# A change to a kernel

A Trainium2 kernel in raw Bass. Each change is traced through the code before it is run; then its result is given, and at the end why.

## The inputs

From the reference program:

~~~python
D_MODEL = 2048
BATCH = 1
SEQ = 256
DEPTH = 2
N_A_LAYERS = DEPTH // 2
N_B_LAYERS = DEPTH - N_A_LAYERS
Q_BLOCK = 128
ROPE_THETA = 10000.0
NORM_EPS = 1e-6
MLA_HEADS = 12
MLA_NOPE_DIM = 128
MLA_ROPE_DIM = 64
MLA_V_DIM = 128
Q_LORA_RANK = 512
KV_LORA_RANK = 512
DIFF_HEADS = 6
DIFF_HEAD_DIM = 128
DIFF_V_DIM = 2 * DIFF_HEAD_DIM
MEM_TOKENS = 256
MEM_HEADS = 4
MEM_HEAD_DIM = 128
D_FF = 5632
CONV_WIDTH = 3
A_IN_WIDTH = Q_LORA_RANK + KV_LORA_RANK + MLA_ROPE_DIM + MEM_HEADS * MEM_HEAD_DIM
B_IN_WIDTH = DIFF_HEADS * 2 * DIFF_HEAD_DIM + MEM_HEADS * MEM_HEAD_DIM
A_OUT_WIDTH = MLA_HEADS * MLA_V_DIM + MEM_HEADS * MEM_HEAD_DIM
B_OUT_WIDTH = DIFF_HEADS * DIFF_V_DIM + MEM_HEADS * MEM_HEAD_DIM
SHARED_KV_WIDTH = DIFF_HEADS * (2 * DIFF_HEAD_DIM + DIFF_V_DIM)
kernel_name = 'hybrid_mla_diffattn_yoco_convffn'
~~~

The reference program's inputs, by name, type and shape:

~~~text
x: float32 [1, 256, 2048]
mem: float32 [1, 256, 2048]
positions: int32 [1, 256]
a_attn_norm_pre: float32 [1, 2048]
a_w_in: float32 [1, 2048, 1600]
a_q_norm: float32 [1, 512]
a_w_uq: float32 [1, 512, 2304]
a_kv_norm: float32 [1, 512]
a_w_ukv: float32 [1, 512, 3072]
a_mem_norm: float32 [1, 2048]
a_w_mem_kv: float32 [1, 2048, 1024]
a_w_o: float32 [1, 2048, 2048]
a_attn_norm_post: float32 [1, 2048]
shared_kv_norm: float32 [2048]
shared_w_kv: float32 [2048, 3072]
b_attn_norm_pre: float32 [1, 2048]
b_w_in: float32 [1, 2048, 2048]
b_lambda_q1: float32 [1, 128]
b_lambda_k1: float32 [1, 128]
b_lambda_q2: float32 [1, 128]
b_lambda_k2: float32 [1, 128]
b_subln: float32 [1, 256]
b_mem_norm: float32 [1, 2048]
b_w_mem_kv: float32 [1, 2048, 1024]
b_w_o: float32 [1, 2048, 2048]
b_attn_norm_post: float32 [1, 2048]
ffn_norm_pre: float32 [2, 2048]
ffn_w_in: float32 [2, 2048, 11264]
ffn_conv_w: float32 [2, 3, 11264]
ffn_conv_b: float32 [2, 11264]
ffn_w_out: float32 [2, 5632, 2048]
ffn_norm_post: float32 [2, 2048]
~~~

## The kernel

This version passes the check below. Parts that the changes do not touch are left out, as marked.

~~~python
import math
from contextlib import ExitStack
import numpy as np
import concourse.bass as bass
from concourse import mybir
P = 128
F32 = mybir.dt.float32
F32R = mybir.dt.float32r
BF16 = mybir.dt.bfloat16
I32 = mybir.dt.int32
ALU = mybir.AluOpType
ACT = mybir.ActivationFunctionType
AX = mybir.AxisListType.X
S = 256
M = 256
TT = S // P
D = 2048
KC = D // P
AH, NOPE, RD = 12, 128, 64
# ... lines 20 to 27 left out
SCALE_A = float(NOPE + RD) ** -0.5
SCALE_B = float(HD) ** -0.5
NEG = -3.0e38
R = 4
# ... lines 32 to 59 left out
T_QPE, T_FFN0, T_KB, T_QB, T_FFN1 = 8, 11, 12, 13, 17
# ... lines 61 to 86 left out
PT_BANK_B, OUT_BANK_B = 4, 6
FREE_B = (5, 7)
def groups_before(phase, kind=None):
    return sum(n for k, n in GROUPS[:phase] if kind in (None, k))
def score_bank_a(t, j=0):
# ... lines 92 to 100 left out
def program(nc, x_in, mem_in, positions, inv_freq, w, vec, out):
    with ExitStack() as ctx:
        sem = lambda name: ctx.enter_context(nc.semaphore(name))
        base = 16512
        def at(name, shape, dt, offset):
            return nc.alloc_sbuf_tensor_at(name, shape, dt, offset=base + offset)
        KB = 1024
        X0, XT0, RING0, KVB0, H0, M0 = 0, 16 * KB, 48 * KB, 96 * KB, 104 * KB, 192 * KB
# ... lines 109 to 118 left out
        mT_hi = at("mT_hi", [P, KC, M], F32R, H0)
        mT_lo = at("mT_lo", [P, KC, M], F32R, H0 + 16 * KB)
        mem = at("mem", [P, 2, D], F32, H0 + 64 * KB)
        gain_rows = at("gain_rows", [P, P], F32, H0 + 80 * KB)
        conv_rows = at("conv_rows", [2 * FC, 2, 4, P], F32, H0 + 81 * KB)
        lam_rows = at("lam_rows", [P, 4, P], F32, H0 + 85 * KB)
        freq = at("freq", [P, 96], F32, H0 + 87 * KB)
# ... lines 126 to 128 left out
        latq_hi = at("latq_hi", [P, 4, S], F32R, H0)
        latq_lo = at("latq_lo", [P, 4, S], F32R, H0 + 4 * KB)
        latk_hi = at("latk_hi", [P, 4, S], F32R, H0 + 8 * KB)
        latk_lo = at("latk_lo", [P, 4, S], F32R, H0 + 12 * KB)
        lat = at("lat", [P, 2, TT, LORA], F32, H0 + 16 * KB)
        qnT = at("qnT", [P, AH, S], F32, H0 + 24 * KB)
        kT_a = at("kT_a", [P, AH, S], F32, H0 + 36 * KB)
        v_a = at("v_a", [P, TT, AH, P], F32, H0 + 48 * KB)
# ... lines 137 to 144 stand in the diff
        v_b = at("v_b", [P, TT, BH, VD], F32, H0 + 44 * KB)
        qT_b = at("qT_b", [P, 2 * BH, S], F32, H0 + 56 * KB)
        qmT_b = at("qmT_b", [P, MH, S], F32, H0 + 68 * KB)
        o_nat = at("o_nat", [P, BH, TT, VD], F32, H0 + 72 * KB)
        probs_d = at("probs_d", [P, 2, 2, 512], F32, XT0)
        pT_d = at("pT_d", [P, 2, 512], F32, XT0 + 8 * KB)
        unread_d = at("unread_d", [P, 4, VD], BF16, XT0 + 16 * KB)
        gain_ob = at("gain_ob", [P, D], F32, H0)
        probs = at("probs", [P, 2, 2, 512], F32, H0 + 12 * KB)
        pT = at("pT", [P, 2, 512], F32, H0 + 20 * KB)
        y_o = at("y_o", [P, TT, D], F32, H0 + 24 * KB)
        gain_o = at("gain_o", [P, D], F32, H0 + 80 * KB)
        hT_hi = at("hT_hi", [P, FC, S], F32R, H0)
        hT_lo = at("hT_lo", [P, FC, S], F32R, H0 + 44 * KB)
        u_gate = at("u_gate", [P, 4, S], F32, H0 + 84 * KB)
        u_value = at("u_value", [P, 4, S], F32, H0 + 40 * KB)
# ... lines 161 to 178 left out
        rstd = at("rstd", [P, TT], F32, m + 4544)
        rstd_mem = at("rstd_mem", [P, TT], F32, m + 4576)
        pos_i = at("pos_i", [P, TT], I32, m + 4544)
        pos_f = at("pos_f", [P, TT], F32, m + 4576)
        inv_sum = at("inv_sum", [P, BH, 4], F32, m + 4608)
# ... lines 184 to 189 stand in the diff
                a = a[:, :, 256:384] if rotary else a[:, :, 0:256]
                return a.rearrange("p c (h n) -> p c h n", h=2)
            a = a.rearrange("p c (h n) -> p c h n", h=2)
            return a[:, :, :, P:P + RD] if rotary else a[:, :, :, 0:P]
        def gain_row(s, c):
# ... lines 195 to 199 left out
        ps = ctx.enter_context(nc.psum_tensor("ps", [P, 8, 512], F32))
# ... lines 201 to 222 left out
        tr_ready = sem("tr_ready")
        tr_copied = sem("tr_copied")
# ... lines 225 to 229 left out
        std_ready = sem("std_ready")
        diag_ready = sem("diag_ready")
        x_piece = sem("x_piece")
        rstd_ready = sem("rstd_ready")
# ... lines 234 to 239 stand in the diff
        lam_exp = sem("lam_exp")
        s_ready = sem("s_ready")
        max_ready = sem("max_ready")
        e_ready = sem("e_ready")
# ... lines 244 to 258 left out
        ITEMS_A = []
        for m in range(MH):
            ITEMS_A += [("mem", m)] + [("mla", 3 * m + k) for k in range(3)]
        T0_B = len(ITEMS_A)
        def probs_b(t):
            return (probs_d if t < BH else probs)[:, t % 2]
        def pT_b(t):
            return (pT_d if t < BH else pT)[:, t % 2]
# ... lines 267 to 269 left out
        def _(sp):
            def load(s, src, per=0, i=None, width=1024):
                if s >= R:
                    sp.wait_ge(lo_ready, val(s - R + 1, per, i))
                dst = w_raw[:, s % R, 0:width]
                sp.dma_start(dst.rearrange("p (c n) -> p c n", c=src.shape[1]), src)\
                    .then_inc(w_landed[s % R], 16)
            def tile(s0, name, steps, n0, per=0, i=None, width=512, first=0):
                cols = slice(n0, n0 + width) if i is None else bass.ds(n0, width)
# ... lines 279 to 347 left out
        def _(pool):
# ... lines 349 to 361 left out
            pool.wait_ge(tr_copied, 4)
# ... lines 363 to 366 left out
            for k, (name, dst, step) in enumerate((("ffn_post0", gain_f, OUT0),
# ... lines 368 to 370 left out
                pool.dma_start(dst[:, :], vec[name].partition_broadcast(P)).then_inc(gain_landed, 16)
        @blk.tensor
        def _(pe):
# ... lines 374 to 377 left out
            def product(s0, steps, tile_no, xhi, xlo, parts, width=512, chunks=2, per=0, i=None,
# ... lines 379 to 386 left out
                for k, parts_now in turns:
# ... lines 388 to 395 left out
                    for c in range(chunks):
# ... lines 397 to 401 left out
                        for mode, bank, o0, on, tok, cols in parts_now:
                            dst = ps[:, bank if bank >= 4 else pair + bank, o0:o0 + on]
# ... lines 404 to 414 left out
                            for q, (st, mv) in enumerate(pairs):
                                mm = nc.tensor.matmul(dst, st, mv, start=first and q == 0,
                                                      stop=last and q == len(pairs) - 1,
                                                      skip_group_check=True)
# ... lines 419 to 477 left out
            done = {"C": 0, "N": 0}
            items_done = [0]
            def phase_free():
                if done["N"]:
                    pe.wait_ge(tr_lo, done["N"])
                if done["C"]:
                    pe.wait_ge(tr_copied, done["C"])
# ... lines 485 to 493 left out
            def latent_transpose(src, scaled_no):
                phase_free()
                pe.wait_ge(diag_ready, scaled_no)
                for g in range(2):
                    plain_transpose(src, g, range(TT)).then_inc(tr_ready, 1)
# ... lines 499 to 501 left out
            def token_row(diag_no):
                pe.wait_ge(diag_ready, diag_no)
                pe.wait_ge(consts_ready, 2)
                nc.tensor.matmul(ps[:, 4, 0:S], ones[:, :],
                                 diag[:, :, :].rearrange("p t n -> p (t n)"), start=True,
                                 stop=True, skip_group_check=True).then_inc(tr_ready, 1)
            def rope_transpose(bank, blocks, rope_no):
                pe.wait_ge(rope_ready, rope_no)
                for k, src in enumerate(blocks):
                    mm = nc.tensor.transpose(ps[:, bank, P * k:P * (k + 1)], src, ident[:, :])
                mm.then_inc(tr_ready, 1)
                done["C"] += 1
            rot = scratch[:, 0].rearrange("p a b -> p (a b)")
            def unrotated_transpose(bank, buffer, rows, raw_no):
                pe.wait_ge(raw_ready, raw_no)
                for t in range(TT):
                    mm = nc.tensor.transpose(ps[:, bank, P * t:P * t + rows],
                                             pe_raw[0:rows, buffer, P * t:P * (t + 1)],
                                             ident[0:rows, 0:rows])
                mm.then_inc(unrotated, 1)
            def attend_a():
                items, n = ITEMS_A, len(ITEMS_A)
                phase_free()
                def scores(t):
                    kind, h = items[t]
# ... lines 527 to 531 left out
                    b = score_bank_a(t)
                    for q in range(TT):
                        if kind == "mem":
                            mm = nc.tensor.matmul(ps[:, b, 256 * q:256 * q + M],
                                                  qmT_a[:, h, q * P:(q + 1) * P], kmT_a[:, h, :],
# ... lines 537 to 562 stand in the diff
                    else:
                        nc.tensor.matmul(dst[:, 0:S], v_a[:, 0, h, :], p[:, 0:S], start=True,
                                         stop=False, skip_group_check=True)
                        mm = nc.tensor.matmul(dst[:, P:S], v_a[:, 1, h, :], p[:, 2 * P:3 * P],
                                              start=False, stop=True, skip_group_check=True)
# ... lines 568 to 578 left out
            def causal(bank, q):
                return nc.tensor.matmul(ps[:, bank, P * 2 * q:P * 2 * q + P], ident_b[:, :],
                                        mask_b[:, :], start=False, stop=True,
                                        skip_group_check=True)
            def probs_transpose(kind, src, bank):
                if kind == "mem":
                    moves = [(256 * q + P * k, 256 * k + P * q) for q in range(2) for k in range(2)]
                else:
                    moves = [(0, 0), (P, P), (2 * P, 2 * P)]
                for a, b in moves:
                    mm = nc.tensor.transpose(ps[:, bank, b:b + P], src[:, a:a + P], ident[:, :])
                mm.then_inc(pT_ready, 1)
            def mem_output(dst, vm, h, p):
                for k in range(2):
                    mm = nc.tensor.matmul(dst[:, 0:S], vm[:, k, h, :], p[:, 256 * k:256 * k + S],
                                          start=k == 0, stop=k == 1)
                return mm
            def scores_b(t):
                if t in (1, 3, 4, 8, 9):
                    pe.wait_ge(e_ready, T0_B + (t - 1 if t >= 8 else t))
                if t in (0, 2):
                    pe.wait_ge(pair_act, BQ_T + 2 + t // 2)
                    pe.wait_ge(pair_dve, BQ_T + 2 + t // 2)
                    pe.wait_ge(tr_copied, c1 + 2 + t)
                if t == 4:
                    pe.wait_ge(tr_copied, c1 + 6)
# ... lines 605 to 608 left out
                if t < BH:
                    for j in range(2):
                        g, b = 2 * t + j, score_bank_b(t, j)
                        for q in range(TT):
                            nk = (q + 1) * P
                            nc.tensor.matmul(ps[:, b, P * q:P * q + nk],
                                             qT_b[:, g, q * P:(q + 1) * P], kT_b[:, g, 0:nk],
                                             start=q == 0, stop=False, skip_group_check=True)
                            mm = causal(b, q)
                else:
                    h, b = t - BH, score_bank_b(t, 0)
                    for q in range(TT):
                        mm = nc.tensor.matmul(ps[:, b, 256 * q:256 * q + M],
                                              qmT_b[:, h, q * P:(q + 1) * P], kmT_b[:, h, :],
                                              start=q == 0, stop=True, skip_group_check=True)
                mm.then_inc(s_ready, 1)
            def transposes_b(t):
                pe.wait_ge(p_ready, T0_B + t + 1)
                pe.wait_ge(pT_copied, T0_B + t)
                probs_transpose("diff" if t < BH else "mem", probs_b(t)[:, 0, :], PT_BANK_B)
            def outputs_b(t):
                pe.wait_ge(pT_copied, T0_B + t + 1)
                pe.wait_ge(o_lo, T0_B + t)
                p, dst = pT_b(t), ps[:, OUT_BANK_B, :]
                if t < BH:
                    nc.tensor.matmul(dst[:, 0:VD], p[:, 0:P], v_b[:, 0, t, :], start=True,
# ... lines 635 to 642 left out
            def sub_transpose(h, base_n):
# ... lines 644 to 651 left out
                mm.then_inc(tr_ready, 1)
            def keep_busy(n, bank=WARM_BANK, block=ident_b[:, :]):
                for _ in range(n):
                    nc.tensor.matmul(ps[:, bank, 0:P], block, block, start=True, stop=True,
                                     skip_group_check=True)
# ... lines 657 to 660 left out
            nc.tensor.transpose(ps[:, 3, 0:N_GAIN], gain_rows[0:N_GAIN, :],
                                ident[0:N_GAIN, 0:N_GAIN]).then_inc(tr_ready, 1)
            pe.wait_ge(consts_ready, 1)
            def mem_group(g):
# ... lines 665 to 667 left out
                plain_transpose(mem, g, range(TT)).then_inc(tr_ready, 1)
# ... lines 669 to 674 left out
            def conv_transposes(k):
                if k == DSTEPS // 2:
                    pe.wait_ge(conv_landed, 16)
                    pe.wait_ge(tr_lo, DSTEPS)
                    for layer in range(2):
# ... lines 680 to 683 left out
                        mm.then_inc(tr_ready, 1)
            def first_mem_tile():
                pair, begun = 2 * (MEMA_T % 2), set()
                def terms(k, c, x_part, w_part):
                    w = w_part[:, (MEMA + k) % R, 512 * c:512 * (c + 1)]
                    for mode, bank, o0, on, tok, cols in kv_parts():
                        a = x_part[:, 2 * k + c, tok]
                        st, mv = (a, cols(w)) if mode == "N" else (cols(w), a)
                        mm = nc.tensor.matmul(ps[:, pair + bank, o0:o0 + on], st, mv,
                                              start=bank not in begun, stop=False,
                                              skip_group_check=True)
                        begun.add(bank)
# ... lines 696 to 721 left out
            done["N"], done["C"] = DSTEPS, 4
# ... lines 723 to 727 left out
            def x_group(g):
                if g >= 4:
                    pe.wait_ge(tr_lo, base_n + g - 3)
                x_transpose(g, range(TT)).then_inc(tr_ready, 1)
# ... lines 732 to 735 left out
            kpe_parts = [("halves", 7, 0, 256, every, (lambda a: a[:, LORA:KVW + RD]))]
# ... lines 737 to 743 left out
            for j in range(6):
                product(UQ + j * LSTEPS, LSTEPS, UQ_T + j, latq_hi, latq_lo, uq_parts(), width=384,
                        after=lambda k: k == 0 and j > 0 and
                        unrotated_transpose(7, (j - 1) % 2, P, 1 + j))
                if j == 0:
                    phase_free()
# ... lines 750 to 761 stand in the diff
            def wide_product(s0, t0, steps, xhi, xlo, late=(), first_chunk=0):
                with pe.Fori(0, 2) as i:
                    for j in range(2):
                        product(s0 + j * steps, steps, t0 + j, xhi, xlo, n_parts(),
# ... lines 766 to 768 left out
            def ffn_in(s_in, t_in, pieces, diag_no):
# ... lines 770 to 776 left out
                for g in range(4):
                    if g % 2 == 0:
                        pe.wait_ge(x_piece, pieces + 3 + g // 2)
                    x_transpose(g, [1]).then_inc(tr_ready, 1)
# ... lines 781 to 783 left out
                done["C"] += 1
                tiles = lambda j, **kw: merged_product(s_in + j * DSTEPS, t_in + j, 4 * (j % 2), **kw)
                def between(k):
                    if k == 0:
                        pe.wait_ge(x_piece, pieces + len(FFN_PIECES))
                    if k < 4:
                        x_transpose(4 + k, range(TT)).then_inc(tr_ready, 1)
# ... lines 791 to 795 left out
                pe.wait_ge(tr_copied, done["C"])
# ... lines 797 to 807 left out
            def skv_transposes(k, part):
                if part == 1 and k == FSTEPS - 2:
                    phase_free()
                    pe.wait_ge(x_piece, PIECES_SKV + 1)
                    for g in range(4):
                        x_transpose(g, [0]).then_inc(tr_ready, 1)
# ... lines 814 to 819 left out
            def skv_first_tile():
                release(SKV_T)
                pair, started = 2 * (SKV_T % 2), set()
                def terms(k, t, x_part, w_part):
                    slot = (SKV + k) % R
                    for c in range(2):
                        mm = nc.tensor.matmul(ps[:, pair + t, :], x_part[:, 2 * k + c, tok_t[t]],
                                              w_part[:, slot, 512 * c:512 * (c + 1)],
                                              start=t not in started, stop=False,
                                              skip_group_check=True)
                        started.add(t)
                    return mm
                def x_group(g, tiles):
                    x_transpose(g, tiles).then_inc(tr_ready, 1)
# ... lines 834 to 874 left out
            for j in range(1, BH):
                skv_tile(j)
                if j >= 3:
                    pe.wait_ge(tr_copied, c0 + j - 2)
# ... lines 879 to 882 left out
            def rope_queries(rope_no):
                pe.wait_ge(tr_copied, c1 + 2 * (rope_no - 14))
# ... lines 885 to 889 left out
            pe.wait_ge(tr_copied, c0 + 4)
# ... lines 891 to 969 left out
        def _(act):
# ... lines 971 to 1012 left out
            def split_transposes(chunks, targets, following=None, start=3):
                for g in range(chunks // 2):
                    count["tr"] += 1
                    act.wait_ge(tr_ready, count["tr"])
# ... lines 1017 to 1024 left out
            def copy_transposed(dst, bank):
                count["tr"] += 1
                act.wait_ge(tr_ready, count["tr"])
                nc.scalar.activation(dst, ps[:, bank, 0:dst.free_size()], ACT.Copy)\
                    .then_inc(tr_copied, 1)
# ... lines 1030 to 1034 left out
            act.wait_ge(tr_copied, 1)
            def mem_hi(g):
                count["tr"] += 1
                act.wait_ge(tr_ready, count["tr"])
                nc.scalar.activation(mT_hi[:, 2 * g:2 * g + 2, :].rearrange("p c m -> p (c m)"),
                                     ps[:, 4 + g % 4, :], ACT.Copy).then_inc(tr_hi, 1)
# ... lines 1041 to 1053 left out
            copy_transposed(rstd_row[:, :], 4)
            def kv_epilogue(t, kT, heads, s_end):
                act.wait_ge(step_used, s_end)
                nc.scalar.activation(kT[:, heads, :].rearrange("p h s -> p (h s)"),
                                     ps[:, 2 * (t % 2), :], ACT.Copy).then_inc(pair_act, 1)
            def mem_v_epilogue(t, v, heads, s_end):
                act.wait_ge(step_used, s_end)
                for u in range(2):
                    a = nc.scalar.activation(v[:, u, heads, :].rearrange("p h n -> p (h n)"),
                                             ps[:, 2 * (t % 2) + 1, 256 * u:256 * (u + 1)], ACT.Copy,
# ... lines 1064 to 1067 left out
            mem_v_epilogue(MEMA_T, vm_a, slice(0, 2), MEMA + DSTEPS)
# ... lines 1069 to 1076 left out
            for layer in range(2):
                copy_transposed(conv[:, layer].rearrange("p j c -> p (j c)"), 5 + layer)
            splits_to(MEMB + AHEAD)
            mem_v_epilogue(MEMA_T + 1, vm_a, slice(2, 4), MEMB)
# ... lines 1081 to 1086 left out
            mem_v_epilogue(MEMB_T, vm_b, slice(0, 2), MEMB + DSTEPS)
            split_transposes(KC, [(GAIN_ROWS["a_pre"], xT_hi)], MEMB + DSTEPS + AHEAD, 0)
            splits_to(QLAT + AHEAD)
            mem_v_epilogue(MEMB_T + 1, vm_b, slice(2, 4), QLAT)
            act.wait_ge(rstd_ready, 1)
            def latent_epilogue(k, t, s_end):
                act.wait_ge(step_used, s_end)
                pr = 2 * (t % 2)
                nc.scalar.activation(lat[:, k, 0, :], ps[:, pr, :], ACT.Copy, scale=rstd[:, 0:1])\
# ... lines 1096 to 1100 left out
            def to_turn(dst, src):
                return nc.scalar.activation(dst, src, ACT.Copy).then_inc(raw_ready, 1)
            def raw_epilogue(t, width, s_end):
                act.wait_ge(step_used, s_end)
                pr = 2 * (t % 2)
                for u in range(TT):
                    a = nc.scalar.activation(rawv[:, u, 0:width], ps[:, pr + u, 0:width], ACT.Copy,
# ... lines 1108 to 1115 left out
            split_transposes(4, [(GAIN_ROWS["q_norm"], latq_hi)])
            splits_to(UQ + AHEAD)
            act.wait_ge(step_used, UQ)
            nc.scalar.activation(qmT_a[:, 0:2, :].rearrange("p h s -> p (h s)"),
                                 ps[:, 2 * (QMEM_T % 2), :], ACT.Copy).then_inc(pair_act, 1)
# ... lines 1121 to 1132 stand in the diff
                    act.wait_ge(unrotated, max(j, 1))
                to_turn(pe_raw[:, j % 2, :], ps[:, pr + 1, 0:S])
                nc.scalar.activation(qnT[:, 2 * j:2 * j + 2, :].rearrange("p h s -> p (h s)"),
                                     ps[:, pr, :], ACT.Copy).then_inc(pair_act, 1)
# ... lines 1137 to 1143 stand in the diff
            def exps(t, kind, bank, dst, scale):
                cuts = ((0, 256), (256, 512)) if kind == "mem" else ((0, P), (P, 3 * P))
                for j in range(2 if kind == "diff" else 1):
                    for q, (a, z) in enumerate(cuts):
                        sc = scale if kind != "mem" else rstd_mem[:, q:q + 1]
                        e = nc.scalar.activation(
                            dst[:, j, a:z], ps[:, bank(t, j), a:z], ACT.Exp, scale=sc,
                            bias=stat[:, t % 4, 2 * j + q:2 * j + q + 1],
                            accum_out=sums[:, t % 4, 2 * j + q:2 * j + q + 1])
                e.then_inc(e_ready, 1)
            def attend_a():
                def exps_a(t):
# ... lines 1156 to 1169 stand in the diff
                    act.wait_ge(o_ready, t + 1)
                    ch = h if kind == "mla" else 12 + h
                    nc.scalar.activation(xT_hi[:, ch, :], ps[:, 6 + t % 2, 0:S], ACT.Copy)\
                        .then_inc(o_hi, 1)
                n = len(ITEMS_A)
# ... lines 1175 to 1181 left out
            def exps_b(t):
# ... lines 1183 to 1185 left out
                exps(t, "diff" if t < BH else "mem", score_bank_b, probs_b(t), SCALE_B)
            def copy_pT_b(t):
# ... lines 1188 to 1191 left out
                nc.scalar.activation(pT_b(t)[:, 0:n], ps[:, PT_BANK_B, 0:n], ACT.Copy)\
                    .then_inc(pT_copied, 1)
            def output_b(t):
# ... lines 1195 to 1203 left out
                else:
                    nc.scalar.activation(xT_hi[:, MEM_CHUNK + t - BH, :], src[:, 0:S], ACT.Copy)\
                        .then_inc(o_hi, 1)
            def sub_hi(h):
                count["tr"] += 1
                act.wait_ge(tr_ready, count["tr"])
                for c in range(2):
                    g0 = GAIN_ROWS["subln"] + c
                    a = nc.scalar.activation(xT_hi[:, 2 * h + c, :],
                                             ps[:, FREE_B[h % 2], 256 * c:256 * c + S], ACT.Copy,
# ... lines 1214 to 1238 left out
            def square_x(t, half, pieces):
# ... lines 1240 to 1244 left out
            def hand_over_to_ffn(last_tile, s_in, gain, pieces):
# ... lines 1246 to 1250 left out
                for g in range(DSTEPS):
                    count["tr"] += 1
                    act.wait_ge(tr_ready, count["tr"])
# ... lines 1254 to 1265 left out
            def hand_over_to_skv(last_tile):
                def hi(g, t=None):
                    count["tr"] += 1
                    act.wait_ge(tr_ready, count["tr"])
# ... lines 1270 to 1291 left out
            def ffn_epilogues(layer, s_in, t_in, g_count):
                splits_to(s_in + CUT)
                def correction(i, j):
                    act.wait_ge(step_used, val(s_in + (j + 1) * DSTEPS, 2 * DSTEPS, i))
                    nc.scalar.activation((u_gate, u_value)[j][:, :, :],
                                         ps[:, 4 * j:4 * j + 4, S:2 * S], ACT.Copy).then_inc(pair_act, 1)
# ... lines 1298 to 1310 left out
                def hi_half(i):
                    act.wait_ge(h_ready, val(g_count + 1, 1, i))
                    nc.scalar.activation(hT_hi[:, bass.ds(i * 4, 4), :], scratch[:, 1],
                                         ACT.Copy).then_inc(h_hi, 1)
# ... lines 1315 to 1391 left out
            nc.scalar.activation(qmT_b[:, 0:2, :].rearrange("p h s -> p (h s)"),
                                 ps[:, 2 * ((BQ_T + 3) % 2), :], ACT.Copy).then_inc(pair_act, 1)
# ... lines 1394 to 1424 left out
        def _(dve):
# ... lines 1426 to 1533 left out
            def mem_lo(g):
# ... lines 1535 to 1537 left out
                nc.vector.tensor_tensor(mT_lo[:, ch, :].rearrange("p c m -> p (c m)"),
                                        ps[:, 4 + g % 4, :],
                                        mT_hi[:, ch, :].rearrange("p c m -> p (c m)").bitcast(F32),
                                        ALU.subtract).then_inc(tr_lo, 1)
# ... lines 1542 to 1563 left out
            dve.wait_ge(tr_copied, 1)
# ... lines 1565 to 1579 left out
            dve.wait_ge(tr_copied, 2)
            mem_k_epilogue(MEMA_T, kmT_a, slice(0, 2), MEMA + DSTEPS)
# ... lines 1582 to 1584 left out
            link(nc.vector.tensor_tensor(neglam[:, 0:1], neglam[:, 3:4], neglam[:, 2:3], ALU.subtract))
            link(nc.vector.tensor_scalar_add(neglam[:, 0:1], neglam[:, 0:1], -LAMBDA_INIT))
            mem_k_epilogue(MEMA_T + 1, kmT_a, slice(2, 4), MEMB)
# ... lines 1588 to 1598 left out
            mem_k_epilogue(MEMB_T, kmT_b, slice(0, 2), MEMB + DSTEPS)
            split_transposes(KC, [(GAIN_ROWS["a_pre"], xT_hi, xT_lo)], MEMB + DSTEPS + AHEAD, 0)
            splits_to(QLAT + AHEAD)
            mem_k_epilogue(MEMB_T + 1, kmT_b, slice(2, 4), QLAT)
            raw = scratch[:, 0].rearrange("p a b -> p (a b)")
            tmp = scratch[:, 1].rearrange("p a b -> p (a b)")
            def rotate(semaphore, value, row, width, c0, half, twice=False, src=None):
                dve.wait_ge(semaphore, value)
                v4 = lambda a: a[:, 0:TT * row].rearrange("p (t n) -> p t n", t=TT)[:, :, 0:width]\
                    .rearrange("p t (g d) -> p t g d", d=2 * half)
                xr, tr = v4(raw), v4(tmp)
                xs = xr if src is None else v4(src)
                g = width // (2 * half)
                wide = [P, TT, g, half]
                cos = cosine[:, :, c0:c0 + half].unsqueeze(2).to_broadcast(wide)
                sin = sine[:, :, c0:c0 + half].unsqueeze(2).to_broadcast(wide)
                a, b = (slice(0, half), slice(half, 2 * half))
                d = nc.vector.tensor_tensor(tr[:, :, :, a], xs[:, :, :, b], sin, ALU.mult)
                if not twice:
                    d.then_inc(pair_dve, 1)
                nc.vector.tensor_tensor(tr[:, :, :, b], xs[:, :, :, a], sin, ALU.mult)
                nc.vector.tensor_tensor(xr[:, :, :, a], xs[:, :, :, a], cos, ALU.mult)
                link(nc.vector.tensor_tensor(xr[:, :, :, b], xs[:, :, :, b], cos, ALU.mult))
                nc.vector.tensor_tensor(xr[:, :, :, a], xr[:, :, :, a], tr[:, :, :, a], ALU.subtract)
                d = nc.vector.tensor_tensor(xr[:, :, :, b], xr[:, :, :, b], tr[:, :, :, b], ALU.add)
                if twice:
                    link(d)
                    rows = raw[:, 0:TT * row].rearrange("p (t n) -> p t n", t=TT)
                    d = nc.vector.tensor_copy(rows[:, :, width:2 * width], rows[:, :, 0:width])
# ... lines 1628 to 1630 left out
                nc.vector.tensor_scalar(lat[:, k, 1, :], ps[:, 2 * (t % 2) + 1, :], rstd[:, 1:2], None,
                                        ALU.mult).then_inc(pair_dve, 1)
                scale_latent(k)
            splits_to(KVLAT + AHEAD)
            latent_epilogue(0, QLAT_T, KVLAT)
# ... lines 1636 to 1643 stand in the diff
                                            rstd[:, t:t + 1], None, ALU.mult)
            link(d)
            for t in range(TT):
                d = nc.vector.scalar_tensor_tensor(
                    out=raw[:, P * t:P * t + RD], in0=ps[:, 6, P * t + RD:P * (t + 1)],
                    scalar=rstd[:, t:t + 1], in1=raw[:, P * t:P * t + RD], op0=ALU.mult, op1=ALU.add)
            link(d)
            rotate(unrotated, 1, P, RD, 0, RD // 2, twice=True)
            splits_to(UQ + AHEAD)
            dve.wait_ge(step_used, UQ)
# ... lines 1654 to 1664 stand in the diff
                if kind == "mem":
                    n = 2
                    d = nc.vector.reduce_max(
                        m4[:, 0:2], ps[:, bank(t, 0), :].rearrange("p (q n) -> p q n", q=2), axis=AX)
                else:
                    n = 4 if kind == "diff" else 2
                    for j in range(n // 2):
                        for q, (a, z) in enumerate(((0, P), (P, 3 * P))):
                            d = nc.vector.reduce_max(m4[:, 2 * j + q:2 * j + q + 1],
                                                     ps[:, bank(t, j), a:z], axis=AX)
                link(d)
                if kind == "mem":
# ... lines 1677 to 1682 left out
            def normalise(t, kind, h, p):
                m4 = stat[:, t % 4, :]
                cuts = ((0, 256), (256, 512)) if kind == "mem" else ((0, P), (P, 3 * P))
                if kind == "diff":
                    link(nc.vector.reciprocal(inv_sum[:, h, :], m4[:, 4:8]))
                    link(nc.vector.scalar_tensor_tensor(
                        out=m4[:, 6:8], in0=inv_sum[:, h, 2:4], scalar=neglam[:, 0:1],
                        in1=m4[:, 4:6], op0=ALU.mult, op1=ALU.mult))
                    for q, (a, z) in enumerate(cuts):
                        d = nc.vector.scalar_tensor_tensor(
                            out=p[:, 0, a:z], in0=p[:, 1, a:z], scalar=m4[:, 6 + q:7 + q],
                            in1=p[:, 0, a:z], op0=ALU.mult, op1=ALU.add)
                else:
                    link(nc.vector.reciprocal(m4[:, 4:6], m4[:, 4:6]))
                    for q, (a, z) in enumerate(cuts):
                        d = nc.vector.tensor_scalar(p[:, 0, a:z], p[:, 0, a:z],
                                                    m4[:, 4 + q:5 + q], None, ALU.mult)
                d.then_inc(p_ready, 1)
            def attend_a():
                def output(t):
                    kind, h = ITEMS_A[t]
                    dve.wait_ge(o_hi, t + 1)
                    ch = h if kind == "mla" else 12 + h
                    nc.vector.tensor_tensor(xT_lo[:, ch, :], ps[:, 6 + t % 2, 0:S],
                                            xT_hi[:, ch, :].bitcast(F32), ALU.subtract)\
                        .then_inc(o_lo, 1)
                n = len(ITEMS_A)
                for t in range(n + 3):
                    if t < n:
                        dve.wait_ge(s_ready, t + 1)
# ... lines 1713 to 1719 stand in the diff
                dve.wait_ge(s_ready, T0_B + t + 1)
                maxima(t, "diff" if t < BH else "mem", score_bank_b, SCALE_B)
            def normalise_b(t):
                dve.wait_ge(e_ready, T0_B + t + 1)
                normalise(t, "diff" if t < BH else "mem", t, probs_b(t))
            def output_b(t):
# ... lines 1726 to 1733 left out
                else:
                    ch = MEM_CHUNK + t - BH
                    nc.vector.tensor_tensor(xT_lo[:, ch, :], src[:, 0:S],
                                            xT_hi[:, ch, :].bitcast(F32), ALU.subtract)\
# ... lines 1738 to 1743 left out
            def sub_lo(h):
                count["N"] += 1
                dve.wait_ge(tr_hi, count["N"])
                for c in range(2):
                    g0 = GAIN_ROWS["subln"] + c
                    d = nc.vector.scalar_tensor_tensor(
                        out=xT_lo[:, 2 * h + c, :], in0=ps[:, FREE_B[h % 2], 256 * c:256 * c + S],
                        scalar=gcol[:, g0:g0 + 1], in1=xT_hi[:, 2 * h + c, :].bitcast(F32),
                        op0=ALU.mult, op1=ALU.subtract)
                d.then_inc(tr_lo, 1)
            attend_a()
            def wide_epilogue(s0, t0, steps, y, gain):
                count["gain"] += 1
                end = s0 + 4 * steps
                for j in range(3):
# ... lines 1759 to 1762 left out
                    pr, cols = 2 * ((t0 + j) % 2), slice(512 * j, 512 * (j + 1))
# ... lines 1764 to 1772 left out
                count["bank"] += 1
                dve.wait_ge(bank_squared, count["bank"])
# ... lines 1775 to 1777 left out
                def piece(t, a, z):
                    cols = slice(a, z)
# ... lines 1780 to 1794 left out
            def hand_over_to_ffn(stage, s_in, t_in, gain, no, copies):
# ... lines 1796 to 1827 left out
                dve.wait_ge(tr_copied, copies)
# ... lines 1829 to 1872 left out
            def ffn_epilogues(layer, s_in, t_in, g_count):
# ... lines 1874 to 1900 left out
                def lo_half(i):
                    dve.wait_ge(h_hi, val(g_count + 1, 1, i))
                    hs = bass.ds(i * 4, 4)
                    nc.vector.tensor_tensor(hT_lo[:, hs, :], scratch[:, 1], hT_hi[:, hs, :].bitcast(F32),
                                            ALU.subtract).then_inc(h_lo, 1)
# ... lines 1906 to 2018 left out
_GAINS = ["a_attn_norm_pre", "a_mem_norm", "b_mem_norm", "b_attn_norm_pre", "shared_kv_norm",
# ... lines 2020 to 2035 left out
def kernel(**inputs):
# ... lines 2037 to 2040 left out
    def give(name, v):
        arrays[f"in_{name}"] = np.ascontiguousarray(v)
        aps[name] = nc.dram_tensor(f"in_{name}", v.shape, mybir.dt.from_np(v.dtype),
                                   kind="ExternalInput").ap()
# ... lines 2045 to 2048 left out
    rows = [given[n].reshape(-1, P) for n in _GAINS]
# ... lines 2050 to 2062 left out
~~~

## The check

Each version is built for the chip and then run in the instruction-level simulator with its race detector on. The run must end, and the outputs must be finite and agree with the reference within bounds. A version can fail by a data race, a semaphore race, a deadlock, NaN or inf, wrong values, a read of memory that it has not written, or a refusal by the build. The simulator fills memory that was never written with NaN and refuses most reads of bytes that still belong to an earlier tile.

## Change 1, to the kernel above

~~~diff
--- before.py
+++ after.py
@@ -137,8 +137,11 @@
         qmT_a = at("qmT_a", [P, MH, S], F32, H0 + 60 * KB)
         kmT_a = at("kmT_a", [P, MH, M], F32, H0 + 64 * KB)
         vm_a = at("vm_a", [P, 2, MH, P], F32, H0 + 68 * KB)
-        qpT = at("qpT", [P, AH // 2, S], F32, H0 + 72 * KB)
-        kpT = at("kpT", [P, 2, S], F32, H0 + 78 * KB)
+        qp_low = at("qp_low", [P, AH // 2, S], F32R, H0 + 72 * KB)
+        qp_high = at("qp_high", [P, AH // 2, S], F32R, H0 + 16 * KB)
+        kp = at("kp", [P, 2, S], F32R, H0 + 78 * KB)
+        probs_a = at("probs_a", [P, 2, 2, 512], F32, H0)
+        pT_a = at("pT_a", [P, 2, 512], F32, H0 + 8 * KB)
         xbT_hi = at("xbT_hi", [P, KC, S], F32R, H0)
         xbT_lo = at("xbT_lo", [P, KC, S], F32R, H0 + 16 * KB)
         kT_b = at("kT_b", [P, 2 * BH, S], F32, H0 + 32 * KB)
@@ -184,6 +187,8 @@
         rstd_m = inv_sum[:, 0, 0:TT]
         ones = at("ones", [P, P], F32, m + 4704)
         assert m + 5216 + base <= 229344
+        def rotary_query(h):
+            return (qp_low if h < AH // 2 else qp_high)[:, h % (AH // 2), :]
         def uq_columns(buffer, s, rotary, sorted_):
             a = buffer[:, s % R, 0:768].rearrange("p (c n) -> p c n", c=2)
             if sorted_:
@@ -234,6 +239,7 @@
         raw_ready = sem("raw_ready")
         unrotated = sem("unrotated")
         rope_ready = sem("rope_ready")
+        rope_lo = sem("rope_lo")
         range_ready = sem("range_ready")
         trig_ready = sem("trig_ready")
         lam_prod = sem("lam_prod")
@@ -537,26 +543,33 @@
                                                   start=q == 0, stop=True, skip_group_check=True)
                             continue
                         nk = (q + 1) * P
-                        dst = ps[:, b, P * q:P * q + nk]
-                        nc.tensor.matmul(dst, qnT[:, h, q * P:(q + 1) * P], kT_a[:, h, 0:nk],
-                                         start=q == 0, stop=False, skip_group_check=True)
-                        nc.tensor.matmul(dst, qpT[:, h // 2, q * P:(q + 1) * P],
-                                         kpT[:, h % 2, 0:nk], start=False, stop=False,
+                        nc.tensor.matmul(ps[:, b, P * q:P * q + nk], qnT[:, h, q * P:(q + 1) * P],
+                                         kT_a[:, h, 0:nk], start=q == 0, stop=False,
                                          skip_group_check=True)
-                        mm = causal(b, q)
+                    if kind == "mla":
+                        pe.wait_ge(rope_lo, 1 + AH // 2)
+                        for q in range(TT):
+                            nk = (q + 1) * P
+                            for half in range(2):
+                                nc.tensor.matmul(ps[:, b, P * q:P * q + nk],
+                                                 rotary_query(h)[:, q * P:(q + 1) * P],
+                                                 kp[:, half, 0:nk], start=False, stop=False,
+                                                 skip_group_check=True)
+                        for q in range(TT):
+                            mm = causal(b, q)
                     mm.then_inc(s_ready, 1)
                 def transposes(t):
                     kind, h = items[t]
                     pe.wait_ge(p_ready, t + 1)
                     if t >= 2:
                         pe.wait_ge(pT_copied, t - 1)
-                    probs_transpose(kind, probs[:, t % 2, 0, :], 4 + t % 2)
+                    probs_transpose(kind, probs_a[:, t % 2, 0, :], 4 + t % 2)
                 def outputs(t):
                     kind, h = items[t]
                     pe.wait_ge(pT_copied, t + 1)
                     if t >= 2:
                         pe.wait_ge(o_lo, t - 1)
-                    p = pT[:, t % 2, :]
+                    p = pT_a[:, t % 2, :]
                     dst = ps[:, 6 + t % 2, :]
                     if kind == "mem":
                         mm = mem_output(dst, vm_a, h, p)
@@ -750,12 +763,14 @@
                 else:
                     if j >= 3:
                         pe.wait_ge(tr_copied, groups_before(T_QPE, "C") + j - 2)
+                        pe.wait_ge(rope_lo, 1 + j - 2)
                     rope_transpose(4 + (j - 1) % 2, qpe_blocks, 1 + j)
             for j in range(6):
                 product(UKV + j * LSTEPS, LSTEPS, UKV_T + j, latk_hi, latk_lo, kv_parts(),
                         after=lambda k: k == 0 and j == 0 and unrotated_transpose(7, 1, P, 7))
                 if j == 0:
                     pe.wait_ge(tr_copied, groups_before(T_QPE, "C") + 4)
+                    pe.wait_ge(rope_lo, 1 + 4)
                     rope_transpose(5, qpe_blocks, 7)
             pe.wait_ge(tr_lo, done["N"])
             attend_a()
@@ -1121,12 +1136,17 @@
             split_transposes(4, [(GAIN_ROWS["kv_norm"], latk_hi)])
             count["tr"] += 1
             act.wait_ge(tr_ready, count["tr"])
-            nc.scalar.activation(kpT[0:RD, 0, :], ps[0:RD, 6, 0:S], ACT.Copy)
-            nc.scalar.activation(kpT[RD:P, 1, :], ps[RD:P, 6, 0:S], ACT.Copy).then_inc(tr_copied, 1)
+            nc.scalar.activation(kp[:, 0, :], ps[:, 6, 0:S], ACT.Copy).then_inc(tr_copied, 1)
+            def rotary_hi(j, bank):
+                count["tr"] += 1
+                act.wait_ge(tr_ready, count["tr"])
+                for h, rows in ((2 * j, slice(0, RD)), (2 * j + 1, slice(RD, P))):
+                    a = nc.scalar.activation(rotary_query(h)[rows, :], ps[rows, bank, 0:S], ACT.Copy)
+                a.then_inc(tr_copied, 1)
             for j in range(6):
                 splits_to(UQ + (j + 1) * LSTEPS + AHEAD)
                 if j:
-                    copy_transposed(qpT[:, j - 1, :], 4 + (j - 1) % 2)
+                    rotary_hi(j - 1, 4 + (j - 1) % 2)
                 act.wait_ge(step_used, UQ + (j + 1) * LSTEPS)
                 pr = 2 * ((UQ_T + j) % 2)
                 if j != 1:
@@ -1137,7 +1157,7 @@
             for j in range(6):
                 splits_to(UKV + (j + 1) * LSTEPS + AHEAD)
                 if j == 0:
-                    copy_transposed(qpT[:, 5, :], 5)
+                    rotary_hi(5, 5)
                 if j == 5:
                     load_table(ACT.Exp)
                 kv_epilogue(UKV_T + j, kT_a, slice(2 * j, 2 * j + 2), UKV + (j + 1) * LSTEPS)
@@ -1156,14 +1176,14 @@
                     act.wait_ge(max_ready, t + 1)
                     if t >= 2:
                         act.wait_ge(pT_ready, t - 1)
-                    exps(t, ITEMS_A[t][0], score_bank_a, probs[:, t % 2], SCALE_A)
+                    exps(t, ITEMS_A[t][0], score_bank_a, probs_a[:, t % 2], SCALE_A)
                 def copy_pT(t):
                     kind, h = ITEMS_A[t]
                     act.wait_ge(pT_ready, t + 1)
                     if t >= 2:
                         act.wait_ge(o_ready, t - 1)
                     n = 512 if kind == "mem" else 3 * P
-                    nc.scalar.activation(pT[:, t % 2, 0:n], ps[:, 4 + t % 2, 0:n], ACT.Copy)\
+                    nc.scalar.activation(pT_a[:, t % 2, 0:n], ps[:, 4 + t % 2, 0:n], ACT.Copy)\
                         .then_inc(pT_copied, 1)
                 def output(t):
                     kind, h = ITEMS_A[t]
@@ -1636,8 +1656,6 @@
             splits_to(QMEM + AHEAD)
             latent_epilogue(1, KVLAT_T, QMEM)
             split_transposes(4, [(GAIN_ROWS["q_norm"], latq_hi, latq_lo)])
-            nc.vector.memset(kpT[RD:P, 0, :], 0.0)
-            nc.vector.memset(kpT[0:RD, 1, :], 0.0)
             dve.wait_ge(unrotated, 1)
             for t in range(TT):
                 d = nc.vector.tensor_scalar(raw[:, P * t:P * t + RD], ps[:, 6, P * t:P * t + RD],
@@ -1654,11 +1672,26 @@
             nc.vector.tensor_copy(qmT_a[:, 2:4, :].rearrange("p h s -> p (h s)"),
                                   ps[:, 2 * (QMEM_T % 2) + 1, :]).then_inc(pair_dve, 1)
             split_transposes(4, [(GAIN_ROWS["kv_norm"], latk_hi, latk_lo)])
+            rotary_no = groups_before(T_QPE, "C")
+            dve.wait_ge(tr_copied, rotary_no)
+            nc.vector.tensor_tensor(kp[:, 1, :], ps[:, 6, 0:S], kp[:, 0, :].bitcast(F32),
+                                    ALU.subtract).then_inc(rope_lo, 1)
+            def rotary_lo(j, bank):
+                dve.wait_ge(tr_copied, rotary_no + j + 1)
+                upper, lower = slice(0, RD), slice(RD, P)
+                for h, rows, other in ((2 * j, upper, lower), (2 * j + 1, lower, upper)):
+                    d = nc.vector.tensor_tensor(rotary_query(h)[other, :], ps[rows, bank, 0:S],
+                                                rotary_query(h)[rows, :].bitcast(F32), ALU.subtract)
+                d.then_inc(rope_lo, 1)
             for j in range(6):
                 splits_to(UQ + (j + 1) * LSTEPS + AHEAD)
+                if j:
+                    rotary_lo(j - 1, 4 + (j - 1) % 2)
                 rotate(unrotated, 2 + j, P, P, 0, RD // 2, src=ps[:, 7, 0:TT * P])
             for j in range(6):
                 splits_to(UKV + (j + 1) * LSTEPS + AHEAD)
+                if j == 0:
+                    rotary_lo(5, 5)
                 v_epilogue(UKV_T + j, v_a, slice(2 * j, 2 * j + 2), UKV + (j + 1) * LSTEPS)
             def maxima(t, kind, bank, scale):
                 m4 = stat[:, t % 4, :]
@@ -1713,7 +1746,7 @@
                         maxima(t, ITEMS_A[t][0], score_bank_a, SCALE_A)
                     if 1 <= t <= n:
                         dve.wait_ge(e_ready, t)
-                        normalise(t - 1, *ITEMS_A[t - 1], probs[:, (t - 1) % 2])
+                        normalise(t - 1, *ITEMS_A[t - 1], probs_a[:, (t - 1) % 2])
                     if t >= 3:
                         output(t - 3)
             def maxima_b(t):
~~~

### Trace

**Step 1. Hunks in order.**
- Allocations: `qpT` and `kpT` go. `qp_low` (H0+72..78 KB), `qp_high` (H0+16..22 KB), `kp` (H0+78..80 KB), all F32R, plus `probs_a` (H0+0..8 KB) and `pT_a` (H0+8..12 KB).
- Helper `rotary_query(h)`; new semaphore `rope_lo`.
- PE scores: non-rotary products for both q, a wait `rope_lo >= 7`, four F32R matmuls, two masks.
- PE transposes and outputs read `probs_a` and `pT_a`.
- PE: `rope_lo` waits before reusing banks 4 and 5.
- ACT: `kp[:, 0]` from bank 6; `rotary_hi` in place of `copy_transposed`; exps and `copy_pT` use the new buffers.
- DVE: two memsets removed; `kp[:, 1]`, `rotary_lo` added; normalise on `probs_a`.

**Step 2. Do the new addresses overlap live data?** `lat` is 2·2·512·4 = 8 KB at 16..24 KB and `qp_high` is 6·256·4 = 6 KB at 16..22. ACT first writes `qp_high` in `rotary_hi(3, ..)` (heads 6, 7), which is after ACT's `split_transposes(4, [(GAIN_ROWS["kv_norm"], latk_hi)])` has waited for the transposes that read `lat`. Those transposes waited on `diag_ready`, behind the scaling of the latents. DVE writes its half only after `tr_copied`. `mT_lo` (16..32) belongs to the earlier memory products. `qnT` starts at 24. The old `probs` at 12..20 would have met `qp_high`, but phase A no longer uses it.

**Step 3. `probs_a` and `pT_a`.** `probs_a` covers `latq_hi/lo`, last read by the UQ products. ACT's first write follows `max_ready`, which follows `s_ready` of item 0, issued by PE after all UQ and UKV matmuls; matmuls complete in order per the Trainium skill's TensorE page. `pT_a` covers `latk_hi`, read by UKV; its first write follows `pT_ready`, later still on PE. `gain_ob` at H0 has its load in lines left out; its name and siblings place it in layer B, and that cannot be checked further. Every phase-A user (exps, normalise, transposes, copy, outputs) was renamed, and `probs_b`/`pT_b` keep the old names for layer B.

**Step 4. Are all bytes of the rotary operands written?** `rotate(..., twice=True)` copies the key to columns 64..127, so bank 6 holds it on both row halves. `kp[:, 0, :]` and `kp[:, 1, :]` are then full 128-row high and residual parts. The removed zeros are not needed. For j=0, ACT writes head 0 rows 0..63 and head 1 rows 64..127. DVE writes head 0 rows 64..127 from PSUM rows 0..63 and head 1 rows 0..63 from rows 64..127. j=2 gives heads 4, 5 in `qp_low[:, 4:6]`; j=3 gives heads 6, 7 in `qp_high[:, 0:2]`; j=5 fills indices 4, 5. All 12 are complete.

**Step 5. Arithmetic.** Head 0 against `kp[:, 0]` gives qhi·khi + qlo·khi; against `kp[:, 1]` it gives qhi·klo + qlo·klo. The sum is q·k. For head 1 the halves swap, while the key halves are identical, so the result is the same.

**Step 6. Accumulation bits.** q=0 starts columns 0..127 and clears the bank; q=1, without start, overwrites columns 128..383 where bits are clear. Rotary and mask matmuls then add on the same columns. No second start falls between. The reorder leaves the sums intact.

**Step 7. Operand legality.** Both rotary operands are F32R, written by instructions whose output is F32R, as `xT_hi/lo` are. The DVE subtract has one PSUM and one SBUF input, starting on the same partition (0 or 64); only the output starts in another quadrant. Does that break a rule? The Trainium skill's VectorE page makes the hang depend on two SBUF inputs in different quadrants, which is absent; its held model treats input and output start quadrants separately. It states no explicit permission for a shifted output, so a small build risk stays.

**Step 8. Semaphore values.** The existing wait at j=3, `groups_before(T_QPE, "C") + 1`, protects query group 0, so `rotary_no` counts the key copy. `dve.wait_ge(tr_copied, rotary_no)` covers `kp`; `rotary_lo(j)` waits `rotary_no + j + 1`, which is `rotary_hi(j)`. `rope_lo` becomes 1 after the key, j+2 after query j. PE at j=3 reuses bank 4 from query 0 and needs 2; the line gives 1+3-2 = 2. At j=5 it needs query 2, value 4, and gets 4. At UKV j=0 bank 5 held query 3, value 5, and gets 5. Scores wait for 7, the last increment. Single incrementing engine, no clears.

**Step 9. Bank conflicts.** ACT and DVE read the same bank, but DVE waits for ACT's last read through `tr_copied`. PE rewrites only after both waits. Bank 4 (query 4) and bank 5 (query 5) are next written by `transposes(0)` and `transposes(1)`, after `p_ready`, which DVE raises after its `rotary_lo` reads. Bank 6 is next an output bank, far behind. Bank 7 is untouched by the new code.

**Step 10. Deadlock around the key.** The key transpose comes before `product` of UQ tile 0. ACT already blocks there having run `splits_to(UQ + AHEAD)`; DVE ran the same split before its new wait. The key transpose waits for `rope_ready` 1 from the earlier `rotate`. It proceeds.

**Step 11. Deadlock in the loop.** DVE trip 1: splits to UQ+2·LSTEPS+AHEAD, then `rotary_lo(0)` waits for `rotary_hi(0)`, which waits for PE's transpose after tile 1. Tile 1 needs its splits (done), `raw_ready` from ACT trip 0, and `rope_ready` 2 from DVE trip 0. It closes. At j=3 PE waits on `rotary_lo(0)`, in DVE trip 1, whose needs lie behind. At j=5, `rotary_lo(4)` precedes `rotate(5)`; its PE transpose follows tile 5 and needs `rotate(4)`, not `rotate(5)`. At UKV j=0, `rotary_lo(5)` needs tile UKV 0, `rotate(5)` and `rope_lo` 5, all earlier on DVE. The `tr_ready` count advances once per `rotary_hi`, as `copy_transposed` did.

**Step 12. Same-engine hazards.** `rotary_lo` reads only PSUM and ACT-written rows, so no DVE read-after-write appears. Its two outputs are disjoint.

**Step 13. Weighing.** No fault was found. The riskiest access is the write of `qp_high` over `lat`, closed by ACT's kv_norm `split_transposes` wait; next is the partition-shifted DVE output. The forecast is a pass, with residual risk in unseen placements and the shift.

Verdict before the run: it passes the check (chance of passing: 84 in 100).

### Result

The version passed the check.

## Why change 1 passed

A near version read memory that it had not written, or went out of bounds:

~~~text
RuntimeError: Attempt to read data for sbuf tensor probs_95 (id: 52) accessed memory that's potentially conflicting with
  - latk_lo_71 (line 106, 
~~~

From that version to this one:

~~~diff
--- before.py
+++ after.py
@@ -1747,5 +1747,5 @@
                     if 1 <= t <= n:
                         dve.wait_ge(e_ready, t)
-                        normalise(t - 1, *ITEMS_A[t - 1], probs[:, (t - 1) % 2])
+                        normalise(t - 1, *ITEMS_A[t - 1], probs_a[:, (t - 1) % 2])
                     if t >= 3:
                         output(t - 3)
~~~

The easiest place to break is the move of the layer A probabilities. `probs` stays at `H0 + 12 * KB` for layer B, while `probs_a` takes `H0`, so every layer A user must change name together. ACT writes through `exps(..., probs_a[:, t % 2], ...)`, PE transposes `probs_a[:, t % 2, 0, :]`, and between them DVE scales the values in place. `normalise(t - 1, *ITEMS_A[t - 1], probs_a[:, (t - 1) % 2])` keeps DVE on the bytes that ACT wrote.

The near version differs in that argument alone. `probs[:, 0]` spans 12 to 16 KB above `H0`, exactly the bytes of `latk_lo`. Before that read no layer A instruction has written them as `probs`, and the simulator refused a read of `probs_95` as conflicting with `latk_lo_71`. The pair is named by the message; the differing argument is layer A's only use of `probs`, and the version without it passed, so the refused read is DVE's normalise. The deciding rule is the check's: most reads of bytes that still belong to an earlier tile are refused.

Had it gone on (not run), PE would have transposed unnormalised values, and the odd buffer's scaling, always of an mla item with 384 columns, would have written 16 to 17.5 KB, over head 6 and the first half of head 7 in `qp_high`.

Another new overlap, `qp_high` over `lat`, is held by ACT's wait on the kv_norm transposes before `rotary_hi(3, ..)`.

The trace in hindsight. The forecast was right. Step 3 decided it: it lists normalise among the renamed users, and step 2 places the old `probs` at 12..20 KB. Step 13 ranked `qp_high` over `lat` first, while the near run shows the rename to be an equally thin place. A recount confirms the `rope_lo` values 2, 3, 4, 5 at bank reuse and 7 before the scores. Step 3 rested on a guess for the unseen load of `gain_ob`; step 2 relied partly on left-out lines for the scaling behind `diag_ready`. The pass settles that the build and simulator accept DVE's output on other partitions than its inputs, and that no conflict with `gain_ob` was reported; it leaves the chip's behaviour open.

To carry over. When one phase's buffer moves to a new name and the old name stays for another phase at overlapping addresses, list every writer, in-place updater and reader of that phase, and check that each uses the new name.
